# A change to a kernel

A Trainium2 kernel in Tile for eight cores. Each change is traced through the code before it is run; then its result is given, and at the end why.

## The inputs

From the reference program:

~~~python
D_MODEL = 1024
BATCH = 1
SEQ = 512
DEPTH = 1
CTX_LEN = 256
GRID_W = 64
W_R = 1280
H_R = 5
BW = W_R // H_R
LRU_C = 8.0
CONV_R = 4
CONV_R_LEFT = 2
W_G = 1024
H_G = 8
GC = W_G // H_G
CHUNK = 128
D_FF = 2816
N_MOD = 6
EPS = 1e-6
OFF_RX = 0
OFF_RG = OFF_RX + W_R
OFF_U = OFF_RG + W_R
OFF_V = OFF_U + W_G
OFF_GR = OFF_V + W_G
OFF_GG = OFF_GR + D_MODEL
N_IN = OFF_GG + D_MODEL
kernel_name = "hybrid_rglru_gmlp_convffn_diffusion_block"
_first_inputs = setup_float32
_narrow_inputs = setup_float32
~~~

The reference program's inputs, by name, type and shape, before any split over the cores:

~~~text
x: bfloat16 [1, 512, 1024]
c: bfloat16 [1, 1024]
ctx: bfloat16 [1, 256, 1024]
c_ctx: bfloat16 [1024]
w_mod: bfloat16 [1, 1024, 6144]
b_mod: bfloat16 [1, 6144]
g_norm1: bfloat16 [1, 1024]
w_in: bfloat16 [1, 1024, 6656]
conv_w: bfloat16 [1, 4, 1280]
conv_b: bfloat16 [1, 1280]
lru_lam: bfloat16 [1, 2, 1280]
lru_wa: bfloat16 [1, 2, 5, 256, 256]
lru_ba: bfloat16 [1, 2, 1280]
lru_wx: bfloat16 [1, 2, 5, 256, 256]
lru_bx: bfloat16 [1, 2, 1280]
g_v: bfloat16 [1, 1024]
w_s: bfloat16 [1, 8, 128, 128]
b_s: bfloat16 [1, 128, 8]
w_pr: bfloat16 [1, 1280, 1024]
w_pg: bfloat16 [1, 1024, 1024]
w_out: bfloat16 [1, 1024, 1024]
g_norm2: bfloat16 [1, 1024]
w_up: bfloat16 [1, 1024, 5632]
ffn_conv_w: bfloat16 [1, 3, 3, 2816]
ffn_conv_b: bfloat16 [1, 2816]
w_down: bfloat16 [1, 2816, 1024]
g_final: bfloat16 [1024]
~~~

## The kernel

This version passes the check below.

~~~python
from concourse import mybir
import concourse.bass as bass
from concourse.libnrt import PhysicalAddress, get_dma_mask_from_physical, logical_to_physical_core_id
from concourse.masks import make_identity
BF = mybir.dt.bfloat16
F32 = mybir.dt.float32
AF = mybir.ActivationFunctionType
OP = mybir.AluOpType
ET = mybir.EngineType
GROUP = [list(range(8))]
HEAD_SRC = [0, 2, 4, 5, 7]
EPS = 1e-6
NLE = "natural_log_exp_and_others"
UORD = (0, 2, 1, 3)
def input_shard_spec():
    return {}
def kernel(tc, ins, outs):
    nc = tc.nc
    out = outs[0]
    V, S, G, T, SY = nc.vector, nc.scalar, nc.gpsimd, nc.tensor, nc.sync
    def send(dst, src, name, **kw):
        with tc.collective(replica_groups=GROUP, shared_outs=[dst], sems=1) as cc:
            (recv,) = cc.sems
            n = cc.remote_dma_broadcast_einops(dst, src, remote_sem=recv, **kw)
            cc.wait_inc(recv, n, acquire=[dst])
    with (tc.sbuf_pool(name="sb", bufs=1) as sb, tc.psum_pool(name="ps", bufs=1) as ps,
          tc.manual_schedule(engines={ET.SP, ET.Activation, ET.PE, ET.DVE, ET.Pool})):
        def t(shape, dt, name, tag=None):
            return sb.tile(shape, dt, name=name, tag=tag or name)
        def bank(name):
            return ps.tile([128, 512], F32, name=name, tag="one", bufs=3)
        def bankb(name):
            return ps.tile([128, 1024], BF, name=name, tag="aux", bufs=1)
        def aux(name):
            return ps.tile([128, 512], F32, name=name, tag="aux", bufs=1)
        def big(name):
            return ps.tile([128, 1024], F32, name=name, tag="big", bufs=2)
        crow = t([16, 128], BF, "crow")
        rows = t([56, 128], BF, "rows")
        rows2 = t([17, 128], BF, "rows2")
        ident = t([128, 128], BF, "ident")
        r8 = lambda v: v.rearrange("(k p) -> k p", p=128)
        S.dma_start(out=crow[0:8, :], in_=r8(ins["c"][0]))
        S.dma_start(out=crow[8:16, :], in_=r8(ins["c_ctx"]))
        S.dma_start(out=rows[0:48, :], in_=r8(ins["b_mod"][0]))
        S.dma_start(out=rows[48:56, :], in_=r8(ins["g_norm1"][0]))
        S.preload_act_table_set(NLE)
        def index(eng):
            p = eng.snap(eng.partition_id(), min_val=0, max_val=7)
            h = nc.s_assert_within(eng.snap((p * 5) >> 3), 0, 4, skip_runtime_bounds_check_because="core index is below 8")
            return p, h
        pid, head = index(SY)
        make_identity(nc, ident[:])
        pidg, headg = index(G)
        lrow = t([11, 256], BF, "lrow")
        frow = t([10, 352], BF, "frow")
        bsrow = t([1, 128], BF, "bsrow")
        wsq = t([128, 128], BF, "wsq")
        hs_ = bass.ds(headg * 256, 256)
        G.dma_start(out=lrow[0:4, :], in_=ins["conv_w"][0][:, hs_])
        G.dma_start(out=lrow[4:5, :], in_=ins["conv_b"][0:1, hs_])
        G.dma_start(out=lrow[5:7, :], in_=ins["lru_lam"][0][:, hs_])
        G.dma_start(out=lrow[7:9, :], in_=ins["lru_ba"][0][:, hs_])
        G.dma_start(out=lrow[9:11, :], in_=ins["lru_bx"][0][:, hs_])
        wmA = t([128, 8, 256], BF, "wmA", "W4")
        wmB = t([128, 8, 512], BF, "wmB", "W8")
        xc = t([128, 6, 1024], BF, "xc", "X12")
        xo = t([64, 1024], BF, "xo")
        wr = t([128, 8, 1024], BF, "wr", "W16")
        wa = t([128, 2, 2, 256], BF, "wa")
        wx = t([128, 2, 2, 256], BF, "wx")
        wpr = t([128, 10, 1024], BF, "wpr", "W20")
        wpg = t([128, 8, 1024], BF, "wpg", "P16")
        wmod = ins["w_mod"][0].rearrange("(k p) n -> p k n", p=128)
        win = ins["w_in"][0].rearrange("(k p) n -> p k n", p=128)
        for k in range(0, 8, 4):
            SY.dma_start(out=wmA[:, k:k + 4, :], in_=wmod[:, k:k + 4, bass.ds(pid * 256, 256)])
        for i in range(4):
            SY.dma_start(out=xc[:, 2 + i, :], in_=ins["x"][0][i * 128:(i + 1) * 128, :])
        onesb = t([128, 128], BF, "onesb")
        V.memset(onesb[:], 1.0)
        epst = t([128, 1], F32, "epst")
        V.memset(epst[:], EPS)
        eps4 = t([128, 1], F32, "eps4")
        V.memset(eps4[:], 4 * EPS)
        qt = t([128, 1], F32, "qt")
        V.memset(qt[:], 0.25)
        pxp = [t([128, 776], BF, f"pxp{i}") for i in range(2)]
        for i in range(2):
            V.memset(pxp[i][:], 0.0)
        def warm(n, mov):
            p = bank("warm")
            for j in range(n):
                T.matmul(p[:], onesb[:], mov, start=(j == 0), stop=(j == n - 1))
        warm(4, pxp[0][:, 0:512])
        pc = bankb("pc")
        T.transpose(pc[:, 0:16], crow[:], ident[0:16, 0:16])
        e1 = t([128, 16], F32, "e1")
        S.activation(e1[:], pc[:, 0:16], AF.Exp, scale=-1.0)
        V.tensor_scalar(e1[:], e1[:], 1.0, None, OP.add)
        V.reciprocal(e1[:], e1[:])
        sc = t([128, 2, 8], BF, "sc")
        V.tensor_tensor(sc[:].rearrange("p a b -> p (a b)"), pc[:, 0:16], e1[:], OP.mult)
        def modcol(dst, w, blk, ncol):
            for k in range(8):
                T.matmul(dst, w[:, k, blk * 128:(blk + 1) * 128], sc[:, 0:ncol, k], start=(k == 0), stop=(k == 7))
        warm(4, pxp[0][:, 0:512])
        pm = bank("pm")
        for m in range(2):
            modcol(pm[:, 2 * m:2 * m + 2], wmA, m, 2)
        mA = t([128, 4], F32, "mA")
        V.tensor_copy(mA[:], pm[:, 0:4])
        V.tensor_copy(wr[:, 0, 0:1], mA[:, 0:1])
        gA = t([128, 16, 2], F32, "gA")
        send(gA[:].rearrange("p (r j) c -> p r (j c)", j=2), mA[:], "gA", repeat="R p f -> S p R f")
        prow = bankb("prow")
        T.transpose(prow[:, 0:56], rows[:], ident[0:56, 0:56])
        cols = t([128, 73], F32, "cols")
        lcol = t([128, 2, 12], F32, "lcol")
        warm(16, pxp[0][:, 0:512])
        G.dma_start(out=rows2[0:8, :], in_=r8(ins["g_norm2"][0]))
        G.dma_start(out=rows2[8:16, :], in_=r8(ins["g_final"]))
        G.dma_start(out=rows2[16:17, :], in_=ins["g_v"][0:1, bass.ds(pidg * 128, 128)])
        G.dma_start(out=frow[0:9, :], in_=ins["ffn_conv_w"][0].rearrange("a b c -> (a b) c")[:, bass.ds(pidg * 352, 352)])
        G.dma_start(out=frow[9:10, :], in_=ins["ffn_conv_b"][0:1, bass.ds(pidg * 352, 352)])
        G.dma_start(out=wsq[:], in_=ins["w_s"][0][bass.ds(pidg, 1)].rearrange("o a b -> (o a) b"))
        G.dma_start(out=bsrow[:], in_=ins["b_s"][0][:, bass.ds(pidg, 1)].rearrange("a o -> o a"), allow_slow_non_contiguous=True)
        gpad = [t([128, 10, 66], BF, f"gpad{i}") for i in range(3)]
        for i in range(3):
            G.memset(gpad[i][:], 0.0)
        for k in range(0, 8, 4):
            SY.dma_start(out=wr[:, k:k + 4, 0:256], in_=win[:, k:k + 4, bass.ds(head * 256, 256)])
        for i in range(2):
            SY.dma_start(out=xc[:, i, :], in_=ins["ctx"][0][i * 128:(i + 1) * 128, :])
        for k in range(0, 8, 4):
            SY.dma_start(out=wr[:, k:k + 4, 512:640], in_=win[:, k:k + 4, bass.ds(pid * 128 + 3584, 128)])
        for d in range(2):
            SY.dma_start(out=wa[:, d], in_=ins["lru_wa"][0][d, bass.ds(head, 1)].rearrange("o (k p) j -> p (o k) j", p=128))
            SY.dma_start(out=wx[:, d], in_=ins["lru_wx"][0][d, bass.ds(head, 1)].rearrange("o (k p) j -> p (o k) j", p=128))
        for k in range(0, 8, 4):
            SY.dma_start(out=wr[:, k:k + 4, 640:768], in_=win[:, k:k + 4, bass.ds(pid * 128 + 2560, 128)])
        SY.dma_start(out=xo[:], in_=ins["x"][0][bass.ds(pid * 64, 64), :])
        for k in range(0, 8, 4):
            SY.dma_start(out=wr[:, k:k + 4, 768:1024], in_=win[:, k:k + 4, bass.ds(pid * 256 + 4608, 256)])
        for k in range(0, 8, 4):
            SY.dma_start(out=wr[:, k:k + 4, 256:512], in_=win[:, k:k + 4, bass.ds(head * 256 + 1280, 256)])
        for k in range(0, 8, 2):
            SY.dma_start(out=wmB[:, k:k + 2, :], in_=wmod[:, k:k + 2, bass.ds(pid * 512 + 2048, 512)])
        for k in range(8):
            SY.dma_start(out=wpg[:, k, :], in_=ins["w_pg"][0][k * 128:(k + 1) * 128, :])
        for k in range(10):
            SY.dma_start(out=wpr[:, k, :], in_=ins["w_pr"][0][k * 128:(k + 1) * 128, :])
        ss = t([128, 6], F32, "ss")
        rs1 = t([128, 6], F32, "rs1")
        xs = t([128, 6, 1024], BF, "xs", "X16")
        def square(i, eng):
            if eng is S:
                S.activation(xs[:, i, :], xc[:, i, :], AF.Square, accum_out=ss[:, i:i + 1])
            else:
                V.scalar_tensor_tensor(xs[:, i, :], xc[:, i, :], 1.0, xc[:, i, :], OP.mult, OP.mult, accum_out=ss[:, i:i + 1])
        def rstd(s):
            S.activation(rs1[:, s], ss[:, s], AF.Ln, scale=1.0 / 1024, bias=epst[:])
            S.activation(rs1[:, s], rs1[:, s], AF.Exp, scale=-0.5)
        dg = t([128, 6, 128], BF, "dg")
        def scale(i):
            V.tensor_scalar(dg[:, i, :], ident[:], rs1[:, i:i + 1], None, OP.mult)
        square(2, S)
        square(3, V)
        V.tensor_copy(cols[:, 0:56], prow[:, 0:56])
        square(4, S)
        square(5, V)
        rstd(slice(2, 6))
        for i in range(2, 6):
            scale(i)
        s1 = t([128, 2, 8], F32, "s1")
        V.tensor_tensor(gA[:], gA[:], cols[:, 0:16].unsqueeze(2).to_broadcast([128, 16, 2]), OP.add)
        for c in range(2):
            V.scalar_tensor_tensor(s1[:, c, :], gA[:, 8:16, c], 1.0, cols[:, 48:56], OP.add, OP.mult)
        for i in range(2):
            T.transpose(prow[:, 64 + 12 * i:75 + 12 * i], lrow[:, i * 128:(i + 1) * 128], ident[0:11, 0:11])
        V.tensor_copy(lcol[:, :, 0:11], prow[:, 64:88].rearrange("p (a b) -> p a b", a=2)[:, :, 0:11])
        cdiag = t([128, 8, 128], BF, "cdiag")
        for j in range(4):
            for i in range(2):
                G.tensor_scalar(cdiag[:, 2 * j + i, :], ident[:], lcol[:, i, j:j + 1], None, OP.mult)
        hT = t([128, 8, 768], BF, "hT", "W12")
        ph = [bank(f"phx{k}") for k in range(3)] + [big("phx3"), big("phx5"), aux("phx7")]
        phx = [ph[0][:], ph[1][:], ph[2][:], ph[3][:, 0:512], ph[3][:, 512:1024], ph[4][:, 0:512], ph[4][:, 512:1024], ph[5][:]]
        for k in range(8):
            for i in range(4):
                T.matmul(phx[k][:, i * 128:(i + 1) * 128], xc[:, 2 + i, k * 128:(k + 1) * 128], dg[:, 2 + i, :], start=True, stop=True)
        def evac_x(k):
            dst = hT[:, k, 256:768]
            if k in (0, 2, 5, 7):
                S.activation(dst, phx[k], AF.Identity, scale=s1[:, 0, k:k + 1], bias=gA[:, k, 0:1])
            else:
                V.tensor_scalar(dst, phx[k], s1[:, 0, k:k + 1], gA[:, k, 0:1], OP.mult, OP.add)
        KO = (0, 1, 2, 3, 5, 4, 7, 6)
        for k in KO:
            evac_x(k)
        square(0, S)
        square(1, V)
        rstd(slice(0, 2))
        scale(0)
        scale(1)
        sp = t([128, 2, 2], F32, "sp")
        ab = t([128, 2, 2], F32, "ab")
        S.activation(ab[:], lcol[:, :, 5:7], AF.Abs)
        S.activation(ab[:], ab[:], AF.Exp, scale=-1.0)
        S.activation(ab[:], ab[:], AF.Ln, bias=1.0)
        V.tensor_scalar(sp[:], lcol[:, :, 5:7], -1.0, 0.0, OP.mult, OP.max)
        V.tensor_tensor(sp[:], sp[:], ab[:], OP.add)
        V.tensor_scalar(sp[:], sp[:], -4.0, None, OP.mult)
        hb = t([128, 2, 4], F32, "hb")
        V.tensor_scalar(hb[:], lcol[:, :, 7:11], 0.5, None, OP.mult)
        prx = [bank(f"prx{i}") for i in range(2)]
        for n, k in enumerate(KO):
            for i in range(2):
                T.matmul(prx[i][:], wr[:, k, i * 128:(i + 1) * 128], hT[:, k, 256:768], start=(n == 0), stop=(n == 7))
        phc = [big(f"phc{j}") for j in range(2)]
        for k in range(8):
            for i in range(2):
                T.matmul(phc[k // 4][:, k % 4 * 256 + i * 128:k % 4 * 256 + i * 128 + 128], xc[:, i, k * 128:(k + 1) * 128], dg[:, i, :], start=True, stop=True)
        S.copy(pxp[0][:, 261:773], prx[0][:])
        V.tensor_copy(pxp[1][:, 261:773], prx[1][:])
        for k in (0, 4, 1, 5, 2, 6, 3, 7):
            dst, src = hT[:, k, 0:256], phc[k // 4][:, k % 4 * 256:k % 4 * 256 + 256]
            if k < 4:
                S.activation(dst, src, AF.Identity, scale=s1[:, 1, k:k + 1], bias=gA[:, k, 1:2])
            else:
                V.tensor_scalar(dst, src, s1[:, 1, k:k + 1], gA[:, k, 1:2], OP.mult, OP.add)
        xr = [t([128, 1024], BF, f"xr{i}") for i in range(2)]
        pcx = []
        for i in range(2):
            p = bank(f"pcx{i}")
            for j in range(4):
                T.matmul(p[:], cdiag[:, 2 * j + i, :], pxp[i][:, 259 + j:771 + j], start=(j == 0), stop=(j == 3))
            pcx.append(p)
        prc = [big(f"prc{i}") for i in range(2)]
        for i in range(2):
            for k in range(8):
                T.matmul(prc[i][:, 0:256], wr[:, k, i * 128:(i + 1) * 128], hT[:, k, 0:256], start=(k == 0), stop=(k == 7))
        S.activation(xr[0][:, 256:768], pcx[0][:], AF.Identity, bias=lcol[:, 0, 4:5])
        V.tensor_scalar(xr[1][:, 256:768], pcx[1][:], lcol[:, 1, 4:5], None, OP.add)
        pv = bank("pv")
        def vmm(n):
            for k in range(8):
                T.matmul(pv[:, n * 128:(n + 1) * 128], hT[:, k, 256 + n * 128:384 + n * 128], wr[:, k, 512:640], start=(k == 0), stop=(k == 7))
        S.copy(pxp[0][:, 2:258], prc[0][:, 0:256])
        V.tensor_copy(pxp[1][:, 2:258], prc[1][:, 0:256])
        S.preload_act_table_set("exp_and_others")
        pcc = [big(f"pcc{i}") for i in range(2)]
        for i in range(2):
            for j in range(4):
                T.matmul(pcc[i][:, 0:256], cdiag[:, 2 * j + i, :], pxp[i][:, j:j + 256], start=(j == 0), stop=(j == 3))
        for i in range(2):
            V.tensor_scalar(xr[i][:, 0:256], pcc[i][:, 0:256], lcol[:, i, 4:5], None, OP.add)
        for i in range(2):
            V.tensor_copy(xr[i][:, 768:1024], xr[i][:, 0:256])
        vq = t([128, 512], F32, "vq", "yl")
        vt = t([128, 512], F32, "vt", "rgel")
        vg = t([128, 4, 128], BF, "vg")
        vgf = vg[:].rearrange("p a b -> p (a b)")
        def vgelu2():
            V.scalar_tensor_tensor(vgf, vt[:], 1.0, pv[:], OP.add, OP.mult)
        vss = t([128, 4], F32, "vss")
        vsq = t([128, 4, 128], BF, "vsq", "sq")
        vssg = t([128, 8, 4], F32, "vssg")
        aall = t([128, 4, 768], F32, "aall", "A12")
        gi, a2, a2p = {}, {}, {}
        fcol = t([128, 3, 10], F32, "fcol")
        fdiag = t([128, 9, 128], BF, "fdiag")
        gfd = t([128, 8, 128], BF, "gfd")
        def xmm(p, o):
            for k in range(8):
                T.matmul(p, wr[:, k, o:o + 128], hT[:, k, 256:768], start=(k == 0), stop=(k == 7))
        mt = {}
        def gates_pe(u):
            d, i = u // 2, u % 2
            pp = {}
            for nm, w in (("r", wa), ("i", wx)):
                pp[nm] = p = big("pg" + nm)
                for (o, a, n) in (((512, 256, 512),) if d == 0 else ((0, 256, 512),)):
                    for k in range(2):
                        T.matmul(p[:, o:o + n], w[:, d, k, i * 128:(i + 1) * 128], xr[k][:, a:a + n], start=(k == 0), stop=(k == 1))
            for nm, w in (("r", wa), ("i", wx)):
                for (o, a, n) in (((256, 0, 256),) if d == 0 else ((512, 768, 256),)):
                    for k in range(2):
                        T.matmul(pp[nm][:, o:o + n], w[:, d, k, i * 128:(i + 1) * 128], xr[k][:, a:a + n], start=(k == 0), stop=(k == 1))
            return pp
        def gates(u, pp):
            d, i = u // 2, u % 2
            full = lambda p: p[:, 256:1024] if d == 0 else p[:, 0:768]
            S.activation(aall[:, u, :], full(pp["r"]), AF.Tanh, scale=0.5, bias=hb[:, i, d:d + 1])
            gi[u] = t([128, 768], BF, f"gi{u}")
            S.activation(gi[u][:], full(pp["i"]), AF.Tanh, scale=0.5, bias=hb[:, i, 2 + d:3 + d])
            if u == 1:
                S.activation(vq[:], pv[:], AF.Square, scale=0.044715 ** 0.5)
                V.scalar_tensor_tensor(vt[:], vq[:], 1.0, pv[:], OP.add, OP.mult)
            x0 = 0 if d == 0 else 256
            V.scalar_tensor_tensor(gi[u][:], gi[u][:], 1.0, xr[i][:, x0:x0 + 768], OP.add, OP.mult)
            S.activation(aall[:, u, :], aall[:, u, :], AF.Exp, scale=sp[:, i, d:d + 1], bias=sp[:, i, d:d + 1])
            if u == 1:
                V.tensor_copy(mB[:], pm2[:, 0:4])
                V.tensor_copy(bsb[:], pm2[:, 128:256])
                S.activation(vt[:], vt[:], AF.Tanh, scale=0.7978845608028654)
                vgelu2()
            if d == 0:
                a2p[i] = t([128, 2, 768], F32, f"a2p{i}", ("a2p", "W8")[i])
            a2[u] = a2p[i][:, d, :]
            V.tensor_tensor(a2[u], aall[:, u, :], aall[:, u, :], OP.mult)
        def root(u):
            mt[u] = t([128, 768], BF, f"m{u}", f"m{UORD.index(u)}")
            S.activation(mt[u][:], a2[u], AF.Sqrt, scale=-0.25, bias=qt[:])
        def scan(u, M):
            if M:
                M.tensor_tensor(gi[u][:], gi[u][:], mt[u][:], OP.mult)
            hs[u] = t([128, 768], BF, f"hs{u}")
            if u < 2:
                V.tensor_tensor_scan(hs[u][:], aall[:, u, :], gi[u][:], 0.0, OP.mult, OP.add)
            else:
                V.tensor_tensor_scan(hs[u][:, ::-1], aall[:, u, ::-1], gi[u][:, ::-1], 0.0, OP.mult, OP.add)
        def y_add(i, E):
            E.tensor_tensor(yl[:, i, :], hs[i][:, 256:768], hs[2 + i][:, 0:512], OP.add)
        def y_mul(i, E):
            E.tensor_tensor(sB[:, i].rearrange("p s f -> p (s f)"), yl[:, i, :], rgel[:, i, :], OP.mult)
        hs = {}
        sA = t([128, 8, 3, 64], BF, "sA")
        sB = t([128, 2, 8, 64], BF, "sB")
        ug = t([128, 512], BF, "ug")
        yg = t([128, 4, 128], BF, "yg")
        s2 = t([128, 8], F32, "s2")
        m2h = t([128, 8], F32, "m2h")
        vr = t([128, 4], F32, "vr")
        pp0 = gates_pe(0)
        pf = bankb("pf")
        for i in range(3):
            n = 128 if i < 2 else 96
            T.transpose(pf[0:n, i * 10:i * 10 + 10], frow[:, i * 128:i * 128 + n], ident[0:10, 0:10])
        T.transpose(pf[:, 128:256], wsq[:], ident[:])
        T.transpose(pf[:, 256:273], rows2[:], ident[0:17, 0:17])
        for k in range(8):
            T.transpose(pf[:, 512 + k * 64:576 + k * 64], xo[:, k * 128:(k + 1) * 128], ident[0:64, 0:64])
        for i in range(3):
            n = 128 if i < 2 else 96
            V.tensor_copy(fcol[0:n, i, :], pf[0:n, i * 10:i * 10 + 10])
        V.tensor_copy(cols[:, 56:73], pf[:, 256:273])
        wsT = t([128, 128], BF, "wsT")
        V.tensor_copy(wsT[:], pf[:, 128:256])
        x1 = t([128, 8, 64], F32, "x1")
        V.tensor_copy(x1[:].rearrange("p a b -> p (a b)"), pf[:, 512:1024])
        gates(0, pp0)
        gates(2, gates_pe(2))
        vmm(0)
        vmm(1)
        pp1 = gates_pe(1)
        vmm(2)
        vmm(3)
        pm2 = aux("pm2")
        for m in range(4):
            modcol(pm2[:, m:m + 1], wmB, m, 1)
        T.matmul(pm2[:, 128:256], onesb[0:1, :], bsrow[:], start=True, stop=True)
        mB = t([128, 4], F32, "mB")
        bsb = t([128, 128], BF, "bsb")
        gB = t([128, 32], F32, "gB")
        with tc.collective(replica_groups=GROUP, shared_outs=[gB[:], vssg[:]], sems=2) as cc:
            gates(1, pp1)
            n0 = cc.remote_dma_broadcast_einops(gB[:].rearrange("p (r j) -> p r j", j=4), mB[:], remote_sem=cc.sems[0], repeat="R p f -> S p R f")
            cc.wait_inc(cc.sems[0], n0, acquire=[gB[:]])
            G.tensor_tensor(vsq[:], vg[:], vg[:], OP.mult)
            pp3 = gates_pe(3)
            S.preload_act_table(AF.Sqrt)
            for u in (0, 2, 1):
                root(u)
            scan(0, V)
            G.tensor_tensor(gi[2][:], gi[2][:], mt[2][:], OP.mult)
            V.tensor_reduce(vss[:], vsq[:], mybir.AxisListType.X, OP.add)
            n1 = cc.remote_dma_broadcast_einops(vssg[:], vss[:], remote_sem=cc.sems[1], repeat="R p f -> S p R f")
            cc.wait_inc(cc.sems[1], n1, acquire=[vssg[:]])
        G.tensor_tensor(gB[:], gB[:], cols[:, 16:48], OP.add)
        shb = t([128, 8], BF, "shb")
        G.tensor_copy(shb[:], gB[:, 8:16])
        scan(2, None)
        S.preload_act_table_set("exp_and_others")
        gates(3, pp3)
        scan(1, G)
        G.tensor_tensor(vssg[:, 0:4, :], vssg[:, 0:4, :], vssg[:, 4:8, :], OP.add)
        G.tensor_tensor(vssg[:, 0:2, :], vssg[:, 0:2, :], vssg[:, 2:4, :], OP.add)
        G.tensor_tensor(vr[:], vssg[:, 0, :], vssg[:, 1, :], OP.add)
        pu = bank("pu")
        xmm(pu[:], 640)
        pgt = [bank(f"pgate{j}") for j in range(2)]
        xmm(pgt[0][:], 768)
        xmm(pgt[1][:], 896)
        prg = big("prg")
        for i in range(2):
            xmm(prg[:, i * 512:(i + 1) * 512], 256 + 128 * i)
        S.preload_act_table(AF.Sqrt)
        root(3)
        S.activation(vr[:], vr[:], AF.Sqrt, scale=1.0 / 1024, bias=eps4[:])
        V.reciprocal(vr[:], vr[:])
        S.preload_act_table(AF.Gelu_apprx_tanh)
        rgel = t([128, 2, 512], BF, "rgel2", "rgel")
        yl = t([128, 2, 512], BF, "yl2", "yl")
        for i in range(2):
            S.activation(rgel[:, i, :], prg[:, i * 512:(i + 1) * 512], AF.Gelu_apprx_tanh)
        S.activation(ug[:], pu[:], AF.Gelu_apprx_tanh)
        rB = t([128, 2, 8, 64], BF, "rB", "xr0")
        rA = t([128, 8, 3, 64], BF, "rA", "W4")
        with tc.collective(replica_groups=GROUP, shared_outs=[rB[:], rA[:]], sems=3) as cc:
            y_add(0, G)
            G.tensor_tensor(vg[:], vg[:], vr[:].unsqueeze(2).to_broadcast([128, 4, 128]), OP.mult)
            wout = t([128, 8, 1024], BF, "wout", "X16")
            wup = t([128, 8, 2, 352], BF, "wup", "X12")
            wu = ins["w_up"][0].rearrange("(k p) (g n) -> p k g n", p=128, g=2)
            for k in range(0, 8, 2):
                for g in range(2):
                    SY.dma_start(out=wup[:, k:k + 2, g, :], in_=wu[:, k:k + 2, g, bass.ds(pid * 352, 352)])
            for k in range(8):
                SY.dma_start(out=wout[:, k, :], in_=ins["w_out"][0][k * 128:(k + 1) * 128, :])
            wshr = t([128, 2, 352], BF, "wshr", "pxp0")
            pws = big("pws")
            for g in range(2):
                if g == 1:
                    psx = aux("psx")
                    for n in range(4):
                        T.matmul(psx[:, n * 128:(n + 1) * 128], vg[:, n, :], wsT[:], start=True, stop=True)
                for k in range(8):
                    T.matmul(pws[:, g * 512:g * 512 + 352], shb[:, k:k + 1].to_broadcast([128, 128]), wup[:, k, g, :], start=(k == 0), stop=(k == 7))
            for j in range(2):
                S.activation(sA[:, :, j, :], pgt[j][:].rearrange("p (s f) -> p s f", s=8), AF.Tanh, scale=0.5)
            S.preload_act_table_set(NLE)
            scan(3, V)
            y_mul(0, V)
            y_add(1, V)
            y_mul(1, V)
            V.scalar_tensor_tensor(yg[:], psx[:].rearrange("p (a b) -> p a b", a=4), cols[:, 72:73], bsb[:].unsqueeze(1).to_broadcast([128, 4, 128]), OP.mult, OP.add)
            V.tensor_tensor(sA[:, :, 2, :], yg[:].rearrange("p a (s f) -> p (a s) f", f=64), ug[:].rearrange("p (s f) -> p s f", s=8), OP.mult)
            for i in range(2):
                n = cc.remote_dma_broadcast_einops(rB[:, i], sB[:, i], remote_sem=cc.sems[i], rearrange="R p S f -> S p R f")
                cc.wait_inc(cc.sems[i], n, acquire=[rB[:, i]])
            n = cc.remote_dma_broadcast_einops(rA[:], sA[:], remote_sem=cc.sems[2], rearrange="R p S a f -> S p R a f")
            cc.wait_inc(cc.sems[2], n, acquire=[rA[:]])
        S.activation(wshr[:], pws[:].rearrange("p (g f) -> p g f", g=2)[:, :, 0:352], AF.Identity, scale=1.0 / 128)
        for j in range(8):
            S.activation(gfd[:, j, :], ident[:], AF.Identity, scale=cols[:, 64 + j:65 + j])
        for j in range(9):
            G.tensor_scalar(fdiag[:, j, :], ident[:], fcol[:, 0, j:j + 1], None, OP.mult)
        wd0 = t([128, 8, 1024], BF, "wd0", "W16")
        wd1 = t([128, 6, 1024], BF, "wd1", "W12")
        wd2 = t([128, 6, 1024], BF, "wd2", "A12")
        wd3 = t([128, 4, 1024], BF, "wd3", "W8")
        wdt = {}
        for r in range(8):
            wdt[0, r] = wd0[:, r, :]
            wdt[1, r] = wd1[:, r, :] if r < 6 else wd3[:, r - 6, :]
            wdt[2, r] = wd2[:, r, :] if r < 6 else wd3[:, r - 4, :]
        def loaddown(i, rs=range(8)):
            n = 128 if i < 2 else 96
            for r in rs:
                SY.dma_start(out=wdt[i, r][0:n, :], in_=ins["w_down"][0][r * 352 + i * 128:r * 352 + i * 128 + n, :])
        def hold(w, src):
            V.tensor_copy(w[0:96, :, 0:1], src.unsqueeze(1).to_broadcast([96, w.shape[1], 1]))
        b3 = lambda p: p[:].rearrange("p (a b) -> p a b", a=8)
        hold(wd0[:, 0:6, :], rB[0:96, 1, 0, 0:1])
        loaddown(0, range(6))
        V.scalar_tensor_tensor(s2[:], gB[:, 16:24], 1.0, cols[:, 56:64], OP.add, OP.mult)
        V.tensor_scalar(m2h[:], gB[:, 0:8], 0.5, None, OP.mult)
        ms2 = t([128, 8], F32, "ms2")
        V.tensor_tensor(ms2[:], m2h[:], s2[:], OP.mult)
        x1s = t([128, 8, 64], F32, "x1s", "W8")
        V.tensor_tensor(x1s[:], x1[:], s2[:].unsqueeze(2).to_broadcast([128, 8, 64]), OP.mult)
        mg = t([128, 8, 64], F32, "mg")
        g4 = lambda a: a.rearrange("p (r j) f -> p r j f", j=2)
        mr = t([128, 8, 64], F32, "mr", "cdiag")
        mm = t([128, 8, 64], BF, "mm")
        ppr = bank("ppr")
        for i in range(2):
            for b in range(8):
                for k in range(i, 10, 2):
                    T.matmul(ppr[:, b * 64:(b + 1) * 64], wpr[:, k, b * 128:(b + 1) * 128], rB[:, i, HEAD_SRC[k // 2], :], start=(b == 0 and k == 0), stop=(b == 7 and k == 9))
        V.scalar_tensor_tensor(g4(mr[:]), rA[:, 0:4, 0:2, :], 1.0, g4(b3(ppr)), OP.add, OP.mult)
        for h in range(2):
            ppg = bank("ppg")
            for b in range(4):
                bb = 4 * h + b
                for r in range(8):
                    T.matmul(ppg[:, b * 64:(b + 1) * 64], wpg[:, r, bb * 128:(bb + 1) * 128], rA[:, r, 2, :], start=(r == 0), stop=(r == 7))
            hh = slice(4 * h, 4 * h + 4)
            V.scalar_tensor_tensor(g4(mg[:, hh, :]), rA[:, 4 + 2 * h:6 + 2 * h, 0:2, :], 1.0, ppg[:, 0:256].rearrange("p (r j f) -> p r j f", r=2, j=2), OP.add, OP.mult)
            V.tensor_tensor(mm[:, hh, :], mg[:, hh, :], mr[:, hh, :], OP.add)
        sq = t([128, 8, 64], BF, "sq2", "sq")
        pss = aux("pss")
        h2o = t([128, 8, 64], BF, "h2o")
        w20 = t([128, 20, 512], BF, "w20", "W20")
        h2 = [w20[:, 0:2, :].rearrange("p a b -> p (a b)").rearrange("p (r k f) -> p r k f", r=8, k=2)]
        h2 += [t([128, 8, 2, 64], BF, f"h2{q}", ("", "h2b", "rgel", "sB")[q])[:] for q in range(1, 4)]
        Lo = t([128, 64], F32, "Lo")
        Lr = t([128, 8, 64], F32, "Lr", "a2p")
        N3 = (128, 128, 96)
        pfg = [bank(f"pfg{i}") for i in range(3)]
        def upmm(p, g, i, ks):
            n = N3[i]
            for k in ks:
                T.matmul(p[0:n, :], wup[:, k, g, i * 128:i * 128 + n], h2[k // 2][:, :, k % 2, :], start=(k == 0), stop=False)
        def upend(p, g, i):
            n = N3[i]
            T.matmul(p[0:n, :], wshr[:, g, i * 128:i * 128 + n], std[:], start=False, stop=True)
        v3 = lambda a: a.rearrange("p (a b) -> p a b", a=8)
        def gate_in(i):
            n = N3[i]
            V.tensor_tensor(gpad[i][0:n, 1:9, 1:65], v3(pfg[i][0:n, :]), v3(r2b[0:n, :]), OP.mult)
        rC = [t([128, 8, 64], BF, f"rC{i}") for i in range(3)]
        def gel(i, src):
            n = N3[i]
            gl = t([128, 512], BF, f"gl{i}", f"m{i}")
            S.activation(gl[0:n, :], src, AF.Gelu_apprx_tanh, bias=fcol[0:n, i, 9:10])
            return gl
        def conv(i, d, nt):
            n = N3[i]
            p = big(f"pfc{i}")
            for j in range(nt):
                a, b = j // 3, j % 3
                T.matmul(p[0:n, 0:512], fdiag[0:n, d + j, 0:n], gpad[i][0:n, a:a + 8, b:b + 64], start=(j == 0), stop=(j == nt - 1))
            return p
        def gelacc(i):
            return gel(i, tp(i, 0))
        def tp(i, j):
            return w20[0:N3[i], 2 + 9 * (i - 1) + j, :] if i else t0[:, j - 6, :]
        t0 = t([128, 3, 512], BF, "t0")
        def prod(i, js, E):
            n = N3[i]
            for j in js:
                a, b = j // 3, j % 3
                src, w = gpad[i][0:n, a:a + 8, b:b + 64], fcol[0:n, i, j:j + 1]
                if E is S:
                    S.activation(v3(tp(i, j)), src, AF.Identity, scale=w)
                else:
                    E.tensor_scalar(v3(tp(i, j)), src, w, None, OP.mult)
        def add(i, *pairs, E=V):
            for a, b in pairs:
                E.tensor_tensor(tp(i, a), tp(i, a), tp(i, b), OP.add)
        def up(i):
            p = bank("pfu")
            upmm(p, 1, i, range(8))
            upend(p, 1, i)
            return p
        def norm(i, gl, E):
            n = N3[i]
            E.tensor_tensor(gl[0:n, :], gl[0:n, :], r2h[0:n, :], OP.mult)
        po = [big(f"po{h}") for h in range(2)]
        with tc.collective(replica_groups=GROUP, shared_outs=[h2[q] for q in range(4)] + [Lr[:]], sems=5) as cc:
            for h, kk in ((0, range(4)), (1, range(4)), (0, range(4, 8)), (1, range(4, 8))):
                for b in range(4):
                    bb = 4 * h + b
                    for k in kk:
                        T.matmul(po[h][:, b * 64:(b + 1) * 64], wout[:, k, bb * 128:(bb + 1) * 128], mm[:, k, :], start=(b == 0 and k == 0), stop=(b == 3 and k == 7))
            for q in range(4):
                for k in (2 * q, 2 * q + 1):
                    V.scalar_tensor_tensor(h2o[:, k, :], po[q // 2][:, k % 4 * 64:k % 4 * 64 + 64], ms2[:, k:k + 1], x1s[:, k, :], OP.mult, OP.add)
                n = cc.remote_dma_broadcast_einops(h2[q].rearrange("p r k f -> p r (k f)"), h2o[:, 2 * q:2 * q + 2, :].rearrange("p k f -> p (k f)"),
                                                   remote_sem=cc.sems[q], repeat="R p f -> S p R f")
                cc.wait_inc(cc.sems[q], n, acquire=[h2[q]])
            for h in range(2):
                hh = slice(4 * h, 4 * h + 4)
                for b in range(4):
                    bb = 4 * h + b
                    V.scalar_tensor_tensor(x1[:, bb, :], po[h][:, b * 64:(b + 1) * 64], m2h[:, bb:bb + 1], x1[:, bb, :], OP.mult, OP.add)
                S.activation(sq[:, hh, :], x1[:, hh, :], AF.Square)
            warm(6, mm[:].rearrange("p a b -> p (a b)"))
            for i in (1, 0):
                upmm(pfg[i], 0, i, range(2))
            for k in range(8):
                T.matmul(pss[:, 0:64], onesb[:], sq[:, k, :], start=(k == 0), stop=(k == 7))
            S.activation(Lo[:], pss[:, 0:64], AF.Ln, scale=1.0 / 1024, bias=epst[:])
            n = cc.remote_dma_broadcast_einops(Lr[:], Lo[:], remote_sem=cc.sems[4], repeat="R p f -> S p R f")
            cc.wait_inc(cc.sems[4], n, acquire=[Lr[:]])
        ya = t([64, 2, 8, 512], BF, "ya", "P16")
        G.memset(ya[:], 0.0)
        std = t([128, 512], BF, "std", "pxp1")
        r2b = t([128, 512], F32, "r2b", "xr1")
        lrf = Lr[:].rearrange("p a b -> p (a b)")
        S.activation(std[:], lrf, AF.Exp, scale=0.5)
        S.activation(r2b[:], lrf, AF.Exp, scale=-0.5)
        S.preload_act_table(AF.Gelu_apprx_tanh)
        r2h = t([128, 512], BF, "r2h")
        S.copy(r2h[:], r2b[:])
        for w in (wd0[:, 6:8, :], wd1, wd3[:, 0:2, :]):
            hold(w, Lr[0:96, 0, 0:1])
        loaddown(0, range(6, 8))
        loaddown(1)
        upmm(pfg[2], 0, 2, range(2))
        for q in (1, 2):
            for i in (1, 0, 2):
                upmm(pfg[i], 0, i, range(2 * q, 2 * q + 2))
        for i in (1, 0, 2):
            upmm(pfg[i], 0, i, range(6, 8))
            upend(pfg[i], 0, i)
            gate_in(i)
        with tc.collective(replica_groups=GROUP, shared_outs=[rC[i][0:N3[i]] for i in range(3)], sems=3) as cc:
            def exchange(i, gl, pu_):
                n = N3[i]
                a = t([128, 8, 64], BF, f"act{i}")
                V.tensor_tensor(a[0:n].rearrange("p s f -> p (s f)"), pu_[0:n, :], gl[0:n, :], OP.mult)
                m = cc.remote_dma_broadcast_einops(rC[i][0:n], a[0:n], remote_sem=cc.sems[i], rearrange="R p S f -> S p R f")
                cc.wait_inc(cc.sems[i], m, acquire=[rC[i][0:n]])
                for w in ((wd2[:, 0:5, :],), (wd2[:, 5:6, :], wd3[:, 2:4, :]), ())[i]:
                    hold(w, a[0:96, 0, 0:1])
                if i < 2:
                    loaddown(2, range(5 * i, 5 + 3 * i))
            prod(1, range(6), S)
            prod(1, (7, 8), G)
            add(1, (7, 8), E=G)
            prod(0, (6, 7, 8), V)
            add(0, (7, 8), (6, 7))
            p0 = conv(0, 0, 6)
            V.tensor_tensor(tp(0, 6), tp(0, 6), p0[:, 0:512], OP.add)
            g0 = gel(0, tp(0, 6))
            norm(0, g0, G)
            u0 = up(0)
            u1 = up(1)
            prod(2, (0, 1, 2), S)
            prod(1, (6,), V)
            add(1, (0, 1), (2, 3), (0, 2), (4, 5), (0, 4), (0, 6))
            exchange(0, g0, u0)
            add(1, (0, 7))
            g1 = gelacc(1)
            norm(1, g1, G)
            prod(2, (3, 4, 5), S)
            prod(2, (6, 7, 8), V)
            add(2, (7, 8), (6, 7), (0, 1))
            exchange(1, g1, u1)
            add(2, (2, 6), (3, 4), (0, 2), (3, 5), (0, 3))
            g2 = gelacc(2)
            norm(2, g2, V)
            u2 = up(2)
            exchange(2, g2, u2)
        S.preload_act_table_set(NLE)
        zp = [aux("za"), bank("zb"), bank("zc")]
        zc = {b: ((0, b) if b < 4 else (1 + (b - 4) // 2, b % 2)) for b in range(8)}
        for i in range(3):
            n = N3[i]
            for b in range(8):
                p, o = zc[b]
                for r in range(8):
                    T.matmul(zp[p][:, o * 64:(o + 1) * 64], wdt[i, r][0:n, b * 128:(b + 1) * 128], rC[i][0:n, r, :],
                             start=(i == 0 and o == 0 and r == 0), stop=(i == 2 and b in (3, 5, 7) and r == 7))
        x2 = t([128, 8, 64], BF, "x2")
        sq2 = t([128, 8, 64], BF, "sq3", "sq")
        pt = [big(f"pt{h}") for h in range(2)]
        zt = t([128, 6, 64], F32, "zt", "mg")
        V.tensor_tensor(zt[:, 0:4, :], zp[0][:, 0:256].rearrange("p (a b) -> p a b", a=4), gB[:, 24:28].unsqueeze(2).to_broadcast([128, 4, 64]), OP.mult)
        V.tensor_tensor(x2[:, 0:4, :], zt[:, 0:4, :], x1[:, 0:4, :], OP.add)
        for k in (4, 5):
            S.activation(zt[:, k, :], zp[1][:, (k - 4) * 64:(k - 3) * 64], AF.Identity, scale=gB[:, 24 + k:25 + k])
        for k in (6, 7):
            V.scalar_tensor_tensor(x2[:, k, :], zp[2][:, (k - 6) * 64:(k - 5) * 64], gB[:, 24 + k:25 + k], x1[:, k, :], OP.mult, OP.add)
        V.tensor_tensor(x2[:, 4:6, :], zt[:, 4:6, :], x1[:, 4:6, :], OP.add)
        for c in (slice(0, 4), slice(6, 8), slice(4, 6)):
            S.activation(sq2[:, c, :], x2[:, c, :], AF.Square)
        ps3 = bank("ps3")
        def tr(k):
            T.matmul(pt[k // 4][0:64, k % 4 * 128:k % 4 * 128 + 128], x2[:, k, :], gfd[:, k, :], start=True, stop=True)
        def ssq(k):
            T.matmul(ps3[0:64, 0:1], sq2[:, k, :], onesb[:, 0:1], start=(k == 0), stop=(k == 5))
        for k in (0, 1, 2, 3, 6, 7):
            tr(k)
        for k in (0, 1, 2, 3):
            ssq(k)
        for k in (4, 5):
            tr(k)
        for k in (6, 7, 4, 5):
            ssq(k)
        r3 = t([64, 1], F32, "r3")
        S.activation(r3[:], ps3[0:64, 0:1], AF.Ln, scale=1.0 / 1024, bias=epst[0:64, :])
        S.activation(r3[:], r3[:], AF.Exp, scale=-0.5)
        yo = t([64, 1024], BF, "yo", "yl")
        ov = out[0].rearrange("(r t) (h d) -> t h r d", t=64, h=2)
        S.activation(yo[:, 0:512], pt[0][0:64, 0:512], AF.Identity, scale=r3[:])
        V.tensor_scalar(yo[:, 512:1024], pt[1][0:64, 0:512], r3[:], None, OP.mult)
        with tc.collective(replica_groups=GROUP, shared_outs=[ya[:]], sems=2) as cc:
            for arm in tc.SwitchCoreId([ET.Pool]):
                rank = arm.logical % 8
                me = arm.pa.phys
                phys = [logical_to_physical_core_id(arm.logical - rank + r, arm.node_id_4) for r in range(8)]
                to = PhysicalAddress.from_phys(phys[0], node_id=arm.node_id_4)
                if rank:
                    for h in range(2):
                        cc.remote_dma(ya[:, h, rank, :], yo[:, h * 512:(h + 1) * 512], remote_sem=cc.sems[h],
                                      pid=to.pnc, routing_id=to.rid, dma_engine_mask=get_dma_mask_from_physical(me, phys[0]))
                else:
                    cc.wait_entry_barrier(synchronizes=[ya[:]])
                    n = sum(get_dma_mask_from_physical(p, phys[0]).bit_count() for p in phys[1:])
                    for h in range(2):
                        cc.wait_inc(cc.sems[h], n, acquire=[ya[:, h]])
        for h in range(2):
            S.dma_start(out=ov[:, h, 0, :], in_=yo[:, h * 512:(h + 1) * 512])
        for h in range(2):
            SY.dma_start(out=ov[:, h, 1:8, :], in_=ya[:, h, 1:8, :])
~~~

## The check

Each version is built for the chip and then run in the instruction-level simulator with its race detector on. The run must end, and the outputs must be finite and agree with the reference within bounds. A version can fail by a data race, a semaphore race, a deadlock, NaN or inf, wrong values, a read of memory that it has not written, or a refusal by the build. The simulator fills memory that was never written with NaN and refuses most reads of bytes that still belong to an earlier tile. Tile gives a tile its slot at its first write; tiles of one tag take their slots in the order in which the code first writes them, while other ready work may be reordered; a deadlock over slots is found when the kernel is built. The race detector takes semaphore waits and drains, with what follows from them, as order. Queue order serves between TensorE's matmuls and transposes, except in the row-tile case below; on another engine it does not order a compute instruction's write after an earlier compute instruction's read, whatever the distance. It also counts as data races, when nothing orders them, two engines on one PSUM bank and 32-partition quadrant, reads included; two matmuls from different row tiles of one tiling mode into one bank and quadrant; and two Pool instructions in which different Q7 cores both read or both write the same 16 partitions, the cores being counted from each operand's start partition. A wait on an engine's compute instruction covers its earlier compute instructions. Most reads of SBUF or PSUM bytes last written under another tensor's name are refused, padding included.

## Change 1, to the kernel above

~~~diff
--- before.py
+++ after.py
@@ -575,8 +575,7 @@
             S.activation(Lo[:], pss[:, 0:64], AF.Ln, scale=1.0 / 1024, bias=epst[:])
             n = cc.remote_dma_broadcast_einops(Lr[:], Lo[:], remote_sem=cc.sems[4], repeat="R p f -> S p R f")
             cc.wait_inc(cc.sems[4], n, acquire=[Lr[:]])
-        ya = t([64, 2, 8, 512], BF, "ya", "P16")
-        G.memset(ya[:], 0.0)
+        ya = wpg[0:64].rearrange("p a b -> p (a b)").rearrange("p (h r f) -> p h r f", h=2, r=8)
         std = t([128, 512], BF, "std", "pxp1")
         r2b = t([128, 512], F32, "r2b", "xr1")
         lrf = Lr[:].rearrange("p a b -> p (a b)")
@@ -678,7 +677,7 @@
         ov = out[0].rearrange("(r t) (h d) -> t h r d", t=64, h=2)
         S.activation(yo[:, 0:512], pt[0][0:64, 0:512], AF.Identity, scale=r3[:])
         V.tensor_scalar(yo[:, 512:1024], pt[1][0:64, 0:512], r3[:], None, OP.mult)
-        with tc.collective(replica_groups=GROUP, shared_outs=[ya[:]], sems=2) as cc:
+        with tc.collective(replica_groups=GROUP, shared_outs=[ya], sems=2) as cc:
             for arm in tc.SwitchCoreId([ET.Pool]):
                 rank = arm.logical % 8
                 me = arm.pa.phys
@@ -689,7 +688,7 @@
                         cc.remote_dma(ya[:, h, rank, :], yo[:, h * 512:(h + 1) * 512], remote_sem=cc.sems[h],
                                       pid=to.pnc, routing_id=to.rid, dma_engine_mask=get_dma_mask_from_physical(me, phys[0]))
                 else:
-                    cc.wait_entry_barrier(synchronizes=[ya[:]])
+                    cc.wait_entry_barrier(synchronizes=[ya])
                     n = sum(get_dma_mask_from_physical(p, phys[0]).bit_count() for p in phys[1:])
                     for h in range(2):
                         cc.wait_inc(cc.sems[h], n, acquire=[ya[:, h]])
~~~

### Trace

1. Hunk 1 drops the tile `ya` `[64, 2, 8, 512]` BF (tag "P16") and `G.memset(ya[:], 0.0)`. `ya` becomes a view of partitions 0–63 of `wpg` (tag "P16", `[128, 8, 1024]` BF). Hunk 2 passes `shared_outs=[ya]` instead of `[ya[:]]`. Hunk 3 passes `synchronizes=[ya]`. No PSUM bank changes, and `sems=2` stays.

2. Shape of the view. `wpg[0:64]` is 64 × 8 × 1024, and merging `a b` gives 8192 elements per partition with step 1. Splitting as `h=2, r=8` leaves f = 8192/16 = 512. Element (h, r, f) sits at h·4096 + r·512 + f. First trip h=0, r=1: 512–1023. Middle h=0, r=7: 3584–4095. Last h=1, r=7: 7680–8191. All lie inside the row, dim 0 steps one partition, and later dims stay within a row. The Trainium skill's SBUF page requires partitions to come from dim 0 only, and this holds. `yo[:, h*512:(h+1)*512]` is 64 × 512, matching `ya[:, h, rank, :]`. `ya[:, h, 1:8, :]` is 64 × 7 × 512, matching `ov[:, h, 1:8, :]`.

3. Is an AP legal where a tile slice stood? `ya[:]` on a tile also yields an AP. The exchange of `h2` lists `h2[q]` in `shared_outs`, where `h2[0]` is `w20[:, 0:2, :]` rearranged by a merge and split, and it is indexed afterwards. The same type of object arrives here.

4. Slots and space. "P16" now has one tile, `wpg`, in its one slot of 8·1024·2 = 16384 bytes. The former `ya` took 2·8·512·2 = 16384 bytes in that slot. The space is equal, and no second tile waits for a release. `wpg` merely lives on to the final stores. No slot cycle can arise from it.

5. Who writes the bytes before the final read? `SY.dma_start(out=ov[:, h, 1:8, :], in_=ya[:, h, 1:8, :])` runs on every core. On ranks 1–7 nothing arrives in the local `ya`; the memset used to fill it. Now the bytes come from `SY.dma_start(out=wpg[:, k, :], ...)` for k = 0..7. k=0 fills elements 0–1023, k=7 fills 7168–8191: the whole row, on all 128 partitions. They were written under the name `wpg` and are read under it, so neither a NaN fill nor another tile's bytes are met.

6. Do those values hurt? Ranks 1–7 store finite weights in rows that formerly got zeros. Zeros were not the result either, so the full output cannot have been taken from those cores. On rank 0, columns r = 1..7 of both halves are overwritten by seven senders, and r = 0 comes from `yo`. The old weights in r = 0 are never stored. Rank 0's result is unchanged.

7. Can a remote write overtake rank 0's matmuls that read `wpg`? The readers are `T.matmul(ppg[...], wpg[:, r, bb * 128:...], rA[:, r, 2, :], ...)`. Formerly the memset stood after them through the slot. Now the collective names the same tile in `shared_outs`, whose earlier accessors are in the access history. The data gives a second chain: both `ppg` groups feed `mg`, then `mm`, then `po`, then `h2o`, which rank 0 broadcasts. Every sender waits on `cc.sems[q]` for `h2[q]`, then runs `upmm`, `exchange`, `zp`, `x2`, and forms `yo` after that. A sender's `yo` therefore follows rank 0's last read of `wpg`. The eight loads had landed before those matmuls. The write-after-read suspicion closes at the `h2` waits.

8. Is rank 0's final store ordered after the arrivals? `cc.wait_inc(cc.sems[h], n, acquire=[ya[:, h]])` still acquires each half, with n summed over `phys[1:]`. Each half has its own semaphore: seven transfers raise `cc.sems[0]`, seven raise `cc.sems[1]`. The counts and masks are untouched.

9. The removed Pool instruction. Its nearest compute neighbours on Pool are the `fdiag` products before it and `prod(1, (7, 8), G)` after it. The latter reads `gpad[1]`, written by `gate_in(1)` on VectorE, and `fcol`; neither depended on the memset. It writes `w20` slices, which the memset never touched. Dependencies are tracked per tensor, so these accesses keep their own waits. No semaphore was attached to the memset by hand.

10. Is the Pool arm changed on ranks 1–7? It reads `yo` and sends to the `wpg` address, which is the same allocation on all cores. The local store reads `wpg` while nobody writes it there, since `to` names `phys[0]` only.

11. Weighing: no fault was found. The riskiest access is the remote write into rank 0's `wpg` after its use as weights; the waits on `h2` before `yo` can exist close it. The uninitialised read left by the missing memset is closed by the eight full loads of `wpg`. The builder's handling of a previously read tile in `shared_outs` is not printed, which leaves a small doubt. The forecast is that the version passes.

Verdict before the run: it passes the check (chance of passing: 88 in 100).

### Result

The version passed the check.

## Why change 1 passed

A near version read memory that it had not written, or went out of bounds:

~~~text
concourse.bass_interp.WorkerFailure: Worker process crashed during simulation: 2 (exit code 1), 4 (exit code 1), 6 (exit code 1)
Worker 2 raised RuntimeError: Attempt to read data for sbuf tensor ya_1114 (id: 115) accessed memory that's potentially conflicting with
- wpg_136 (line 29, id: 22)
(The other workers' errors are in this exception's `raised`, and on stderr.)
~~~

From that version to this one:

~~~diff
--- before.py
+++ after.py
@@ -576,5 +576,5 @@
             n = cc.remote_dma_broadcast_einops(Lr[:], Lo[:], remote_sem=cc.sems[4], repeat="R p f -> S p R f")
             cc.wait_inc(cc.sems[4], n, acquire=[Lr[:]])
-        ya = t([64, 2, 8, 512], BF, "ya", "P16")
+        ya = wpg[0:64].rearrange("p a b -> p (a b)").rearrange("p (h r f) -> p h r f", h=2, r=8)
         std = t([128, 512], BF, "std", "pxp1")
         r2b = t([128, 512], F32, "r2b", "xr1")
@@ -678,5 +678,5 @@
         S.activation(yo[:, 0:512], pt[0][0:64, 0:512], AF.Identity, scale=r3[:])
         V.tensor_scalar(yo[:, 512:1024], pt[1][0:64, 0:512], r3[:], None, OP.mult)
-        with tc.collective(replica_groups=GROUP, shared_outs=[ya[:]], sems=2) as cc:
+        with tc.collective(replica_groups=GROUP, shared_outs=[ya], sems=2) as cc:
             for arm in tc.SwitchCoreId([ET.Pool]):
                 rank = arm.logical % 8
@@ -689,5 +689,5 @@
                                       pid=to.pnc, routing_id=to.rid, dma_engine_mask=get_dma_mask_from_physical(me, phys[0]))
                 else:
-                    cc.wait_entry_barrier(synchronizes=[ya[:]])
+                    cc.wait_entry_barrier(synchronizes=[ya])
                     n = sum(get_dma_mask_from_physical(p, phys[0]).bit_count() for p in phys[1:])
                     for h in range(2):
~~~

The easiest place to break is the last store, `SY.dma_start(out=ov[:, h, 1:8, :], in_=ya[:, h, 1:8, :])`. It is printed outside the `SwitchCoreId` arms, so cores that receive nothing read their own `ya` too. The removed `G.memset(ya[:], 0.0)` used to write those bytes under the name `ya`. In the passing version `ya` is a view of `wpg`, and `SY.dma_start(out=wpg[:, k, :], ...)` for k from 0 to 7 has written all 8192 elements of each partition under that same name.

The near version kept `t([64, 2, 8, 512], BF, "ya", "P16")` but, as its diff shows, had no memset after it either. The last store is the only local read of `ya` in the code. The message names tensor `ya_1114` reading bytes that conflict with `wpg_136`: the same slot, last written under another name. Workers 2, 4 and 6 crashed, all of them non-root ranks if worker numbers are ranks. The deciding rule is the check's: most reads of bytes last written under another tensor's name are refused, and the last store's read of `ya` is one of them.

The other risk is a peer's push into rank 0's weights while `T.matmul(ppg...)` still reads them. It closes because those products feed `mm` and `h2o`, and each sender's `yo` depends on rank 0's `h2` slices through `cc.wait_inc(cc.sems[q], n, acquire=[h2[q]])`. That call holds no engine by itself; it makes the sender's later reads of `h2[q]` in `upmm` wait for the full count, rank 0's share included.

On a chip. No chip run of this version is shown, and a pass in the simulator leaves that open.

The trace in hindsight. The forecast was right. Step 5 decided it: the eight loads cover elements 0 to 8191 on every partition under the name `wpg`. Step 7 closed the other real risk, the remote write after the weight reads.

The recount agrees: 8·1024·2 and 2·8·512·2 are both 16384 bytes; rank 7 at h=1 ends at 7·512 + 4096 + 511 = 8191.

Step 7's use of `shared_outs` and the access history rested on the builder's behaviour, but its data chain stands without that. Step 11 left open how the builder takes a tile already read; the result settles that it builds and runs without a reported race. Step 6's claim that only rank 0's output counts was an inference; the pass fits it.

To carry over. When a zero-fill of a receive buffer is removed, check every core that reads the buffer without receiving into it, and ask under which tensor name those bytes were last written. When the buffer becomes a view of used weights, follow the data from their last read to each remote sender.
